# A change to a kernel

A Trainium2 kernel in raw Bass. Each change is traced through the code before it is run; then its result is given, and at the end why.

## The inputs

From the reference program:

~~~python
D_MODEL = 2048
BATCH = 1
SEQ = 256
DEPTH = 1
N_MIXERS = 2
N_META = 16
CONV_WIDTH = 31
HEAD_DIM = 64
N_HEADS = D_MODEL // HEAD_DIM
N_KV_HEADS = N_HEADS // 8
GROUP = N_HEADS // N_KV_HEADS
WINDOW = 128
BLOCK = 128
N_BUCKETS = 32
MAX_DISTANCE = 128
D_FF = ((8 * D_MODEL + 3 * 256 - 1) // (3 * 256)) * 256
QKV_WIDTH = (N_HEADS + 2 * N_KV_HEADS) * HEAD_DIM
RMS_EPS = 1e-6
LN_EPS = 1e-5
NEG_INF = -1e30
CHUNK = 64
CONV_WIDTH_2 = 1024
CONV_K = 3
SGU_WIDTH = 1024
SGU_HEADS = 8
SGU_HEAD_DIM = SGU_WIDTH // SGU_HEADS
SGU_BLOCK = 128
N_BRANCH = 2
IN_COLS = 3 * CONV_WIDTH_2 + 2 * SGU_WIDTH + N_BRANCH * D_MODEL
N_GROUPS = 4
EXPERTS_PER_GROUP = 4
N_EXPERTS = N_GROUPS * EXPERTS_PER_GROUP
TOP_K_INNER = 2
D_EXPERT = D_MODEL // 4
EPS = 1e-6
_drawn_inputs = setup_inputs
def setup_inputs(seed=0):
    out = dict(first_inputs(seed))
    for name, value in second_inputs(seed + 1).items():
        if name != "x":
            out[name + "_2"] = value
    return out
def setup_inputs(seed=0):
    import zlib
    import numpy as np
    out = dict(_drawn_inputs(seed))
    spreads = {}
    factors = {'norm_ffn_post': 3.191,
     'norm_mix_g_2': 3.529,
     'sgu_ln_g_2': 8.0,
     'sgu_ln_b_2': 29.941,
     'sgu_b_s_2': 6.987,
     'norm_ffn_g_2': 4.716,
     'b_router_group_2': 4.571,
     'b_router_expert_2': 64.0,
     'norm_final_g_2': 7.892}
    for name, (base, spread) in spreads.items():
        noise = np.random.default_rng([zlib.crc32(name.encode()), seed]).standard_normal(out[name].shape)
        drawn = base * np.exp(spread * noise) if base else spread * noise
        out[name] = jnp.asarray(drawn.astype(out[name].dtype))
    for name, factor in factors.items():
        out[name] = (out[name] * factor).astype(out[name].dtype)
    return out
~~~

## The kernel

This version passes the check below. Parts that the changes do not touch are left out, as marked.

~~~python
from contextlib import ExitStack, contextmanager
import concourse.bass as bass
from concourse import mybir
ALU = mybir.AluOpType
ACT = mybir.ActivationFunctionType
AX_X = mybir.AxisListType.X
F32 = mybir.dt.float32
F32R = mybir.dt.float32r
BF16 = mybir.dt.bfloat16
I32 = mybir.dt.int32
P = 128
PANEL = 2048
# ... lines 13 to 25 left out
    before = [t.k for t, _ in counted]
# ... lines 27 to 41 left out
):
# ... lines 43 to 48 left out
    NC = D // BANK
# ... lines 50 to 79 left out
    G = UP + 2 * CT
    MOE = G + KT
# ... lines 82 to 88 left out
    with ctx:
# ... lines 90 to 114 left out
        st = sb("st", [P, 96])
# ... lines 116 to 161 left out
        EPS_AT, LN_EPS_AT, WARM = 88, 89, 90
# ... lines 163 to 169 left out
        FIRST_ROWS, FIRST_TURN = (4, 5, 6, 7), (3, 1, 2, 4)
# ... lines 171 to 295 left out
        def _(sp):
# ... lines 297 to 312 left out
            def first_panel(s):
                m, g = divmod(s, 2)
                panel(0, s, columns(w_in, g * D + m * P), P, first=True)
            first_panel(0)
            first_panel(1)
# ... lines 318 to 323 left out
            first_panel(2)
            first_panel(3)
# ... lines 326 to 392 left out
            with sp.Fori(0, GROUPS) as g:
                job(g * JOB + MOE, g * PER)
# ... lines 395 to 397 left out
            with sp.If(extra > GROUPS):
                job(MOE + GROUPS * JOB, over * PER)
# ... lines 400 to 407 left out
        def _(pool):
# ... lines 409 to 413 left out
            pool.affine_select(out=ident[:, :], in_=ident[:, :], compare_op=ALU.not_equal, fill=1.0, base=0,
# ... lines 415 to 453 left out
            pool.affine_select(out=wsT[:, 0, :], in_=wsT[:, 0, :], compare_op=ALU.is_gt, fill=0.0, base=0,
# ... lines 455 to 472 left out
        def _(a):
            own = Tally(act_own)
            fn = nc.scalar.activation
            def hi(n, s):
                if not (isinstance(n, int) and n + s < 2):
                    a.wait_ge(mm_done, n + (s - 1))
                a.wait_ge(raw_in[s % RING], n * 4 + (16 * (s // RING) + 16))
                fn(whi[:, s % 2, :], raw[:, s % RING, :], ACT.Copy).then_inc(hi_ready, 1)
            def expert_hi(n, s):
                a.wait_ge(whi_used, n + (s - 1 - MOE))
                a.wait_ge(lo_ready, n + (s - 1 - B))
                a.wait_ge(raw_in[s % RING], n * 4 + (16 * (s // RING) + 16))
                fn(whi[:, s % 2, :], raw[:, s % RING, :], ACT.Copy).then_inc(hi_ready, 1)
            def root(src, dst, scale, eps):
                fn(dst, src, ACT.Sqrt, bias=eps, scale=scale).then_inc(root_ready, 1)
            def warm(q):
                fn(st[:, WARM + q:WARM + q + 1], st[:, EPS_AT:EPS_AT + 1], ACT.Sqrt)
# ... lines 490 to 504 left out
            root(st[:, SS:SS + 3], st[:, RT:RT + 3], 1.0 / D, st[:, EPS_AT:EPS_AT + 1])
            a.wait_ge(vec_ready, 1)
            for k in range(KT):
                if k == 2:
                    hi(0, 0)
                if k == 10:
                    hi(0, 1)
# ... lines 512 to 514 left out
            def a_group(g):
                for s in range(4):
# ... lines 517 to 519 left out
                    hi(g * 4, s + 2)
                    if s % 2:
                        fn(sgA[:, m, :], ps[:, 4 + s, 0:TM], ACT.Sigmoid,
# ... lines 523 to 545 left out
            def silu_tile(j, s):
                a.wait_ge(z_ready, j + (s + 1))
                a.wait_ge(u_ready, j + (s - 1 + 2))
                fn(sg[:, s % 2, :], xs[:, s % 2, :], ACT.Sigmoid).then_inc(zs_ready, 1)
# ... lines 550 to 565 left out
            def b_group(j, last=False):
                for s in range(4):
                    if not (last and s >= 2):
                        hi(j + B, s + 2)
# ... lines 570 to 577 left out
            def post(q, n):
                warm(q)
                for b in range(TOK * NC):
# ... lines 581 to 585 left out
                    if b in (NC, TOK * NC - 1):
                        u = b // NC - (b == NC)
                        a.wait_ge(var_ready, 3 + 2 * q + u + 1)
                        bias = st[:, BIAS2 + u:BIAS2 + u + 1] if q else st[:, EPS_AT:EPS_AT + 1]
                        root(st[:, SS + u:SS + u + 1], st[:, RT + u:RT + u + 1], 1.0 / D, bias)
                hi(n, 0)
# ... lines 592 to 594 left out
            def row_roots(q):
                a.wait_ge(ssq_ready, 2 + 10 * q + 10)
                for t in range(TOK):
                    root(st[:, SS + t:SS + t + 1], st[:, RT + t:RT + t + 1], 1.0 / D, st[:, EPS_AT:EPS_AT + 1])
            def pre(ssq_at, added):
                for t in range(TOK):
# ... lines 601 to 603 left out
                    root(st[:, SS + t:SS + t + 1], st[:, RT + t:RT + t + 1], 1.0 / D, st[:, EPS_AT:EPS_AT + 1])
            def turn(count, gain, bank, n, panels):
                for k in range(KT):
                    if k in panels:
                        hi(n, panels[k])
# ... lines 609 to 615 left out
            hi(C, 2)
# ... lines 617 to 621 left out
            def c_group(g, first=False):
                for s in range(4):
                    a.wait_ge(mm_done, g * 4 + (C + s + 1))
                    half(g * 4 + F_C, s, 4 + s)
                    if not (first and s == 0):
                        hi(g * 4 + C, s + 2)
                    if s % 2:
                        a.wait_ge(feat_free, g * 4 + (F_C + s + 4))
                        a.wait_ge(hid_ready, g * 2 + (s // 2 + 2 - 1))
                        fn(sg[:, s // 2, :], xs[:, s // 2, :], ACT.Sigmoid).then_inc(sig_c, 1)
# ... lines 632 to 634 left out
            def rows(n0, src, step, count, ready):
                def group(j, last=False):
                    for s in range(4):
                        if not (last and s >= 2):
                            hi(j + n0, s + 2)
# ... lines 640 to 652 left out
            for q in range(1, 8):
                hi(ZV, q + 2)
# ... lines 655 to 658 left out
            def v_sigmoids(bs):
                for b in bs:
                    a.wait_ge(varg, b + 1)
                    fn(vscr[:, b * BANK:(b + 1) * BANK], vscr[:, b * BANK:(b + 1) * BANK], ACT.Sigmoid).then_inc(vsig, 1)
            def halves(n0, f0, j, first=False):
                for s in range(4):
                    a.wait_ge(mm_done, j + (n0 + s + 1))
                    half(j + f0, s, 4 + s)
                    hi(j + n0, s + 2)
# ... lines 668 to 670 left out
            for t in range(TOK):
                a.wait_ge(var_ready, 7 + t + 1)
                fn(st[:, RT + t:RT + t + 1], st[:, MV + 2 * t + 1:MV + 2 * t + 2], ACT.Sqrt, bias=st[:, EPS_AT:EPS_AT + 1]).then_inc(root_ready, 1)
# ... lines 674 to 677 left out
            with a.Fori(0, (CT) // 4) as r:
                j = r * 4
                for s in range(4):
# ... lines 681 to 683 left out
                    hi(j + U, s + 2)
# ... lines 685 to 687 left out
                    fn(sg[:, s % 2, :], sg[:, s % 2, :], ACT.Sigmoid).then_inc(usig, 1)
            a.sem_inc(gate_ready, 2)
            def gt_group(j, last=False):
                for s in range(4):
# ... lines 692 to 695 left out
                    if not (last and s == 3):
                        hi(j + GT, s + 2)
                    fn(tile_of(tiles, j, s), xs[:, s % 2, :], ACT.Sigmoid).then_inc(gate_ready, 1)
# ... lines 699 to 702 left out
            for q in range(4):
# ... lines 704 to 708 left out
                if q == 1:
                    hi(UP, 1)
            with a.Fori(0, (2 * CT) // 4) as r:
                j = r * 4
                for s in range(4):
# ... lines 714 to 716 left out
                    hi(j + UP, s + 2)
# ... lines 718 to 720 left out
            def g_group(j, last=False):
                for s in range(4):
                    if not (last and s >= 2):
                        hi(j + G, s + 2)
# ... lines 725 to 734 left out
            def row_root(t):
                a.wait_ge(rsum_ready, t + 1)
                root(st[:, SS + t:SS + t + 1], st[:, RT + t:RT + t + 1], 1.0 / D, st[:, EPS_AT:EPS_AT + 1])
# ... lines 738 to 747 left out
            def token_hi(q):
                for t in range(TOK):
                    a.wait_ge(xn_ready, t * NC + q + 1)
                    a.wait_ge(rscale_ready, t + 1)
                    fn(tH[:, t, q * BANK:(q + 1) * BANK], tmp[:, t, q * BANK:(q + 1) * BANK], ACT.Copy,
                       scale=st[:, RS + t:RS + t + 1]).then_inc(thi_ready, 1)
# ... lines 754 to 757 left out
            def gathered_hi(count, q, bank=None):
                b = 3 - 2 * (q % 2) if bank is None else bank
                a.wait_ge(rows_turned, count + (q + 1))
                fn(xg[:, 0, 4 * q:4 * q + 4, :].rearrange("p k c -> p (k c)"), ps[:, b, :], ACT.Copy).then_inc(xg_hi, 1)
            def turned_hi(count, dst):
                a.wait_ge(hid_turned, count)
                fn(dst[:, 0, :, :].rearrange("p k c -> p (k c)"), ps[:, 2, :], ACT.Copy).then_inc(hT_hi, 1)
            def result_hi(count=None):
                for c in range(NC):
                    if count is not None and c < NC - 1:
                        a.wait_ge(y_full, count + c + 1)
                    elif count is not None:
                        a.wait_ge(mm_done, jobs * JOB + MOE)
                    fn(yh[:, 0, c * BANK:(c + 1) * BANK], ps[:, 4 + c, :], ACT.Copy).then_inc(y_hi, 1)
            def silu_gate(done):
                a.wait_ge(mm_done, done)
                fn(gsl, ps[:, 0, :], ACT.Sigmoid).then_inc(sig_g, 1)
            def job_rest(jb, n):
                a.wait_ge(slot_done, jb + 1)
                fn(SelT, ps[:, 3, 0:2 * P].rearrange("p (t c) -> p t c", t=TOK), ACT.Copy).then_inc(selT_ready, 1)
                fn(st[:, SLOTW:SLOTW + PER], ps[:, 3, 2 * P:2 * P + PER], ACT.Copy).then_inc(selT_ready, 1)
                def gate_up(n, s0, turn_at):
                    for q in range(6):
                        expert_hi(n, s0 + q)
                    turned_hi(turn_at, hT)
                    silu_gate(n + (s0 + 4))
                    expert_hi(n, s0 + 6)
                    expert_hi(n, s0 + 7)
                with a.Fori(0, PER - 2) as e:
                    gate_up(n + e * 12, 8, jb * PER + e + 1)
                    for r in range(4):
                        expert_hi(n + e * 12, 16 + r)
                gate_up(n, JOB - 16, jb * PER + PER - 1)
                expert_hi(n, JOB - 8)
                gathered(jb * 4 + 4, 0)
                expert_hi(n, JOB - 7)
                gathered(jb * 4 + 4, 1)
                expert_hi(n, JOB - 6)
                gathered_hi(jb * 4 + 4, 0)
                gathered(jb * 4 + 4, 2)
                expert_hi(n, JOB - 5)
                turned_hi(jb * PER + PER, hT_last)
                gathered_hi(jb * 4 + 4, 1)
                expert_hi(n, JOB - 4)
                gathered(jb * 4 + 4, 3)
                gathered_hi(jb * 4 + 4, 2)
                expert_hi(n, JOB - 3)
# ... lines 805 to 834 stand in the diff
            a.wait_ge(jobs_ready, 1)
            jobs = nc.scalar.value_load(sti[0:1, 0:1], min_val=GROUPS, max_val=GROUPS + 1)
            with a.Fori(1, jobs) as jb:
                n = jb * JOB + MOE
                hi(n, 0)
                hi(n, 1)
                result_hi()
                for q in range(2, 6):
                    expert_hi(n, q)
                silu_gate(n + 4)
                expert_hi(n, 6)
                expert_hi(n, 7)
                job_rest(jb, n)
            warm(5)
            result_hi(jobs * (NC - 1))
            for c in range(NC):
                for t in range(TOK):
                    a.wait_ge(fin_added, 2 * c + t + 1)
                    fn(raw[:, c, t * BANK:(t + 1) * BANK], h[:, t, c * BANK:(c + 1) * BANK], ACT.Square,
                       accum_out=st[:, SSQ + NC * t + c:SSQ + NC * t + c + 1]).then_inc(fin_sq, 1)
            a.wait_ge(fin_sum, 2)
            for t in range(TOK):
                root(st[:, SS + t:SS + t + 1], st[:, RT + t:RT + t + 1], 1.0 / D, st[:, EPS_AT:EPS_AT + 1])
            a.wait_ge(fin_scale, 2)
            for c in range(NC):
                a.wait_ge(fin_gained, c + 1)
                tc = tmp[:, 1, c * BANK:(c + 1) * BANK]
                fn(tc, tc, ACT.Copy, scale=st[:, RS + 1:RS + 2]).then_inc(fin_t1, 1)
        @block.vector
        def _(v):
            own = Tally(dve_own)
            V = nc.vector
            def lo(n, s):
                v.wait_ge(hi_ready, n + (s + 1))
                V.tensor_tensor(wlo[:, s % 2, :], raw[:, s % RING, :], whi[:, s % 2, :], ALU.subtract).then_inc(lo_ready, 1)
            def expert_lo(n, s):
                v.wait_ge(mm_done, n + (s - 1))
                lo(n, s)
            def flat(x3):
                return x3.rearrange("p k c -> p (k c)")
            def tile_of(t, j, s):
                if isinstance(j, int):
                    return t[:, j + s, :]
                return t[:, ds(j + s, 1), :].rearrange("p a c -> p (a c)")
            V.memset(st[:, 0:EPS_AT], 0.0).then_inc(var_ready, 1)
            V.memset(st[:, EPS_AT:EPS_AT + 1], RMS_EPS).then_inc(var_ready, 1)
# ... lines 881 to 1137 left out
            def ch_group(g, between=()):
                for s in range(4):
# ... lines 1140 to 1142 left out
                    if between:
                        between[s]()
# ... lines 1145 to 1246 left out
            def row_add(t, c):
                if t * NC + c < TOK * NC - 1:
                    v.wait_ge(tok_done, 14 + t * NC + c + 1)
                else:
                    v.wait_ge(mm_done, MOE)
# ... lines 1252 to 1271 left out
            def token_lo(q):
                for t in range(TOK):
                    v.wait_ge(thi_ready, q * TOK + t + 1)
                    V.scalar_tensor_tensor(out=tL[:, t, q * BANK:(q + 1) * BANK], in0=tmp[:, t, q * BANK:(q + 1) * BANK],
                                           scalar=st[:, RS + t:RS + t + 1], in1=tH[:, t, q * BANK:(q + 1) * BANK],
                                           op0=ALU.mult, op1=ALU.subtract).then_inc(tlo_ready, 1)
# ... lines 1278 to 1295 left out
            gate = cols(8).rearrange("p (t c) -> p t c", t=TOK)
            pg = cols(2)
            zz = cols(2)
            rank = cols(2)
            inlow = cols(2)
            slot = cols(TOK * (GROUPS + 2)).rearrange("p (t c) -> p t c", t=TOK)
            ovf = cols(4)
            num = cols(4)
            jf = cols(2)
            low = cols(2)
            pick = cols(TOK * EXPERTS).rearrange("p (t g e) -> p t g e", t=TOK, g=GROUPS)
            assert at[0] <= 512 and OHG == TOK * NL + 2 + 16 and GATE == OHG + 32
            dg = st[:, 56:64].rearrange("p (t c) -> p t c", t=TOK)
            eg = st[:, 64:72].rearrange("p (t c) -> p t c", t=TOK)
            d1 = st[:, 72:80].rearrange("p (t c) -> p t c", t=TOK)
            e1 = st[:, 80:88].rearrange("p (t c) -> p t c", t=TOK)
            def bc(x2, n):
                return x2.rearrange("p (t a) -> p t a", a=1).to_broadcast([P, TOK, n])
            for i in range(GROUPS):
                V.memset(pri[:, :, i], float(GROUPS - i))
                V.memset(num[:, i:i + 1], float(i))
            V.memset(slot[:, :, GROUPS + 1], 0.0)
            def first_max(oh, d):
                step(V.tensor_scalar(eq, d, 0.0, None, ALU.is_equal))
                step(V.tensor_tensor(eq, eq, pri, ALU.mult))
                step(V.reduce_max(mx, eq, AX_X))
                step(V.tensor_tensor(oh, eq, bc(mx, 4), ALU.is_equal))
            def select(jb):
                for t in range(TOK):
                    V.tensor_scalar(Sel[:, t, :], iota, slot[:, t, ds(jb, 1)], None, ALU.is_equal).then_inc(sel_ready, 1)
            v.wait_ge(tri_ready, 2)
            own.mark(V.tensor_copy(iota, iota.bitcast(I32)))
            v.wait_ge(bias_in, 32)
            v.wait_ge(rscale_ready, 2)
            v.wait_ge(logits_done, 1)
            for t in range(TOK):
                own.mark(V.scalar_tensor_tensor(out=lg[:, t, :], in0=ps[:, t, 0:NL], scalar=st[:, RS + t:RS + t + 1], in1=brow[:, :],
                                                op0=ALU.mult, op1=ALU.add))
            own.wait(v)
            step(V.reduce_max(mx, lg[:, :, 0:GROUPS], AX_X))
            V.tensor_tensor(dg, lg[:, :, 0:GROUPS], bc(mx, 4), ALU.subtract).then_inc(r_shift, 1)
            v.wait_ge(r_shift, 1)
# ... lines 1338 to 1343 stand in the diff
            step(V.tensor_tensor(eq, ohg, rk, ALU.mult))
            step(V.reduce_sum(rank, eq, AX_X))
            step(V.tensor_scalar(inlow, rank, float(P), None, ALU.is_lt))
            step(V.tensor_scalar(rank, rank, 1.0, None, ALU.add))
            step(V.tensor_tensor(low, inlow, rank, ALU.mult))
            step(V.tensor_tensor(slot[:, :, 0:GROUPS], ohg, bc(low, GROUPS), ALU.mult))
            select(0)
            def overflow():
                step(V.tensor_tensor(low, rank, low, ALU.subtract))
                step(V.tensor_scalar(zz, inlow, float(P), float(-P), ALU.mult, ALU.add))
                step(V.tensor_tensor(slot[:, :, GROUPS], low, zz, ALU.add))
                step(V.reduce_sum(jf[:, 0:1], ovf, AX_X))
                step(V.tensor_scalar(jf[:, 0:1], jf[:, 0:1], float(GROUPS), None, ALU.add))
                step(V.tensor_tensor(ovf, ovf, num, ALU.mult))
                step(V.reduce_sum(jf[:, 1:2], ovf, AX_X))
                V.tensor_copy(sti[:, :], jf).then_inc(jobs_ready, 1)
            def chosen_logits():
                le = lg[:, :, GROUPS:GROUPS + EXPERTS].rearrange("p t (g e) -> p t g e", e=PER)
                og = ohg.rearrange("p t (g a) -> p t g a", a=1).to_broadcast([P, TOK, GROUPS, PER])
                step(V.tensor_tensor(pick, le, og, ALU.mult))
                step(V.reduce_sum(sel, pick.rearrange("p t g e -> p t e g"), AX_X))
# ... lines 1365 to 1372 stand in the diff
                first_max(oh2, sel)
                step(V.tensor_tensor(oh1, oh1, oh2, ALU.add))
            def chosen_gates():
                v.wait_ge(r_exp, 2)
                step(V.tensor_tensor(gate, oh1, e1, ALU.mult))
                step(V.reduce_sum(zz, gate, AX_X))
                step(V.reduce_sum(pg, eg, AX_X))
                step(V.tensor_tensor(zz, zz, pg, ALU.mult))
                step(V.reciprocal(zz, zz))
                V.tensor_tensor(gate, gate, bc(zz, 4), ALU.mult).then_inc(gates_done, 1)
            def gathered_lo(count, q, bank=None):
                v.wait_ge(xg_hi, count + (q + 1))
                b = 3 - 2 * (q % 2) if bank is None else bank
                V.tensor_tensor(flat(xg[:, 1, 4 * q:4 * q + 4, :]), ps[:, b, :], flat(xg[:, 0, 4 * q:4 * q + 4, :]),
                                ALU.subtract).then_inc(xg_lo, 1)
            def turned_lo(count, dst):
                v.wait_ge(hT_hi, count)
                V.tensor_tensor(flat(dst[:, 1, :, :]), ps[:, 2, :], flat(dst[:, 0, :, :]), ALU.subtract).then_inc(hT_lo, 1)
            def result_lo(count, chunks=range(NC)):
                for c in chunks:
                    v.wait_ge(y_hi, count + (c + 1))
                    V.tensor_tensor(yh[:, 1, c * BANK:(c + 1) * BANK], ps[:, 4 + c, :], yh[:, 0, c * BANK:(c + 1) * BANK],
                                    ALU.subtract).then_inc(y_lo, 1)
            def take(t, count, chunks=range(NC), bank=4):
                for c in chunks:
                    v.wait_ge(scat_done, count + (NC * t + c + 1))
                    hc = h[:, t, c * BANK:(c + 1) * BANK]
                    V.tensor_tensor(hc, hc, ps[:, bank + c, :], ALU.add).then_inc(add_done, 1)
            def silu_gate(count):
                v.wait_ge(sig_g, count)
                V.tensor_tensor(gsl, gsl, ps[:, 0, :], ALU.mult).then_inc(gsl_ready, 1)
            def hidden(n, last, weight, count):
                v.wait_ge(mm_done, n + last)
# ... lines 1406 to 1412 stand in the diff
                def gate_up(n, s0, count, turn_at):
                    for q in range(1, 6):
                        expert_lo(n, s0 + q)
                    turned_lo(turn_at, hT)
                    silu_gate(count)
                    expert_lo(n, s0 + 6)
                    expert_lo(n, s0 + 7)
                with v.Fori(0, PER - 2) as e:
                    gate_up(n + e * 12, 8, jb * PER + e + 2, jb * PER + e + 1)
                    expert_lo(n + e * 12, 16)
                    expert_lo(n + e * 12, 17)
                    hidden(n + e * 12, 16, e + (SLOTW + 1), jb * PER + e + 2)
# ... lines 1425 to 1430 stand in the diff
                expert_lo(n, JOB - 7)
                expert_lo(n, JOB - 6)
                gathered_lo(jb * 4 + 4, 0)
                expert_lo(n, JOB - 5)
                turned_lo(jb * PER + PER, hT_last)
                gathered_lo(jb * 4 + 4, 1)
                expert_lo(n, JOB - 4)
                gathered_lo(jb * 4 + 4, 2)
                expert_lo(n, JOB - 3)
# ... lines 1440 to 1467 stand in the diff
            with v.Fori(1, jobs) as jb:
                n = jb * JOB + MOE
                lo(n, 0)
                result_lo(jb * 4, (0, 1))
                lo(n, 1)
                result_lo(jb * 4, (2, 3))
                expert_lo(n, 2)
                take(0, jb * 8, (0,))
                expert_lo(n, 3)
                take(0, jb * 8, (1, 2))
                expert_lo(n, 4)
                take(0, jb * 8, (3,))
                expert_lo(n, 5)
                silu_gate(jb * PER + 1)
                take(1, jb * 8, (0,))
                expert_lo(n, 6)
                take(1, jb * 8, (1, 2))
                expert_lo(n, 7)
                take(1, jb * 8, (3,))
                expert_lo(n, 8)
                job_rest(jb, n)
            result_lo(jobs * 4, (0, 1))
            for c in range(NC):
                for t in range(TOK):
                    v.wait_ge(fin_scat, 2 * c + t + 1)
                    hc = h[:, t, c * BANK:(c + 1) * BANK]
                    V.tensor_tensor(hc, hc, ps[:, 4 * (1 - t) + c, :], ALU.add).then_inc(fin_added, 1)
                if c + 2 < NC:
                    result_lo(jobs * 4, (c + 2,))
            v.wait_ge(fin_sq, TOK * NC)
            for t in range(TOK):
                V.reduce_sum(st[:, SS + t:SS + t + 1], st[:, SSQ + NC * t:SSQ + NC * (t + 1)], AX_X).then_inc(fin_sum, 1)
            for t in range(TOK):
                v.wait_ge(root_ready, 14 + t + 1)
                V.reciprocal(st[:, RS + t:RS + t + 1], st[:, RT + t:RT + t + 1]).then_inc(fin_scale, 1)
            v.wait_ge(fin_scale, 1)
            v.wait_ge(gain_in, 112)
            for c in range(NC):
                V.scalar_tensor_tensor(out=tmp[:, 0, c * BANK:(c + 1) * BANK], in0=h[:, 0, c * BANK:(c + 1) * BANK],
                                       scalar=st[:, RS:RS + 1], in1=gB[:, c * BANK:(c + 1) * BANK],
                                       op0=ALU.mult, op1=ALU.mult).then_inc(fin_t0, 1)
        @block.tensor
        def _(pe):
# ... lines 1511 to 1649 left out
            def last_row_pair(n, step, between=None):
# ... lines 1651 to 1666 left out
                for c in range(NC):
# ... lines 1668 to 1674 left out
                    if between:
                        between(c)
            def row_stage(n0, step, count, between=None):
# ... lines 1678 to 1683 left out
                last_row_pair(n0 + count - 4, step + count - 4, between)
# ... lines 1685 to 1809 left out
            feature_stage(GT, F_E + GT - CH, 2 * KT)
            def up_group(j, arrival=None):
                for s in range(4):
                    for b in range(2):
                        i = feature_panel(j + UP, s, j * 2 + (F_UP + 2 * s + b + 1), 4 + (2 * s + b) % 4,
                                          k0=(s % 2) * CT, count=CT, part=b, width=2 * P,
                                          arrival=arrival if s < 2 and b == 0 else None)
                    i.then_inc(mm_done, 1)
            up_group(0, arrival=lambda k: pe.wait_ge(pair_lo, k // 4 + 1))
            with pe.Fori(1, (2 * CT) // 4) as r:
                up_group(r * 4)
            pe.wait_ge(feat_free, F_END + 4)
            pe.wait_ge(vm_ready, 4)
            for b in range(8):
                open_bank(b)
            NL = GROUPS + EXPERTS
            def turn_tokens(t, c):
                pe.wait_ge(add_done, 16 + t * NC + c + 1)
                for k in range(4):
                    i = tr(ps[:, t * NC + c, k * P:(k + 1) * P], h[:, t, (4 * c + k) * P:(4 * c + k + 1) * P], ident[:, :])
                i.then_inc(tt_turned, 1)
            def logits(t, c):
                pe.wait_ge(tt_ready if t else tt_first, c + 1)
                if t == 0 and c == 0:
                    pe.wait_ge(wr_scaled, 1)
                for k in range(4 * c, 4 * c + 4):
                    i = mm(ps[:, t, 0:NL], tiles[:, k, t * P:(t + 1) * P], wr[:, k, :], start=(k == 0), stop=(k == KT - 1))
                return i
            def first_rows(c):
                turn_tokens(0, c)
                if c >= 2:
                    logits(0, c - 2)
            def fill(count):
                for _ in range(count):
                    mm(ps[:, 3, 0:P], ones[:, :], ones[:, :], start=True, stop=True)
            row_stage(G, S_G, KT, first_rows)
            turn_tokens(1, 0)
            turn_tokens(1, 1)
            turn_tokens(1, 2)
            logits(0, 2)
            turn_tokens(1, 3)
            logits(0, 3)
# ... lines 1852 to 1858 stand in the diff
            tri = wsT[:, 0, :]
            mm(ps[:, 2, 0:4], tri, ohg[:, 0:4], start=True, stop=True)
            mm(ps[:, 2, 4:8], ones[:, :], ohg[:, 0:4], start=True, stop=False)
# ... lines 1862 to 1868 stand in the diff
                    pe.wait_ge(tlo_ready, TOK * (q + 1))
                else:
                    pe.wait_ge(rows_ready, count + q)
                for t in range(TOK):
                    for src in (tH, tL):
                        i = mm(ps[:, bank, :], Sel[:, t, :], src[:, t, q * BANK:(q + 1) * BANK],
                               start=(t == 0 and src is tH), stop=(t == TOK - 1 and src is tL))
                i.then_inc(gath_done, 1)
            def turn_rows(count, q, bank=None):
                pe.wait_ge(rows_ready, count + (q + 1))
                if q >= 2 and bank is None:
                    pe.wait_ge(xg_lo, count + q - 1)
                b = 3 - 2 * (q % 2) if bank is None else bank
                for k in range(4):
                    i = tr(ps[:, b, k * P:(k + 1) * P], tok_rows[:, (4 * q + k) * P:(4 * q + k + 1) * P], ident[:, :])
                i.then_inc(rows_turned, 1)
            def in_panel(n, s, q, bank):
                pe.wait_ge(hi_ready, n + (s + 1))
                for o in range(2):
                    for k in range(4):
                        i = mm(ps[:, bank, :], xg[:, o, 4 * q + k, :], whi[:, s % 2, k * DE:(k + 1) * DE],
                               start=(q == 0 and o == 0 and k == 0), stop=False)
                i.then_inc(whi_used, 1)
                pe.wait_ge(lo_ready, n + (s + 1 - B))
                for k in range(4):
                    i = mm(ps[:, bank, :], xg[:, 0, 4 * q + k, :], wlo[:, s % 2, k * DE:(k + 1) * DE],
                           start=False, stop=(q == 3 and k == 3))
                i.then_inc(mm_done, 1)
            def expert_in(n, s0, bank):
                for q in range(4):
                    in_panel(n, s0 + q, q, bank)
            def down_panel(n, s, r, src):
                def banks(o, w):
                    for c in range(NC):
                        i = mm(ps[:, 4 + c, :], src[:, o, r, :], w[:, s % 2, c * BANK:(c + 1) * BANK],
                               start=False, stop=True, skip_group_check=True)
                    return i
                pe.wait_ge(hi_ready, n + (s + 1))
                banks(0, whi)
                banks(1, whi).then_inc(whi_used, 1)
                pe.wait_ge(lo_ready, n + (s + 1 - B))
                banks(0, wlo).then_inc(mm_done, 1)
# ... lines 1911 to 1938 left out
            def slots():
                pe.wait_ge(gates_done, 1)
                for t in range(TOK):
                    tr(ps[:, 3, t * P:(t + 1) * P], Sel[:, t, :].bitcast(F32), ident[:, :])
                for t in range(TOK):
                    i = mm(ps[:, 3, 2 * P:2 * P + PER], Sel[:, t, :].bitcast(F32), gates[:, 4 * t:4 * t + 4],
                           start=(t == 0), stop=(t == TOK - 1))
                i.then_inc(slot_done, 1)
            def job_rest(jb, n):
                def gate_up(n, s0, count):
                    pe.wait_ge(gsl_ready, count)
                    expert_in(n, s0, 0)
                    turn_hidden(count)
                    expert_in(n, s0 + 4, 1)
                for b in range(4, 8):
                    open_bank(b)
                with pe.Fori(0, PER - 2) as e:
                    gate_up(n + e * 12, 8, jb * PER + e + 1)
                    pe.wait_ge(hT_lo, jb * PER + e + 1)
                    for r in range(ET):
                        down_panel(n + e * 12, 16 + r, r, hT)
                pe.wait_ge(gsl_ready, jb * PER + PER - 1)
                expert_in(n, JOB - 16, 0)
                turn_hidden(jb * PER + PER - 1)
                in_panel(n, JOB - 12, 0, 1)
                in_panel(n, JOB - 11, 1, 1)
                in_panel(n, JOB - 10, 2, 1)
                pe.wait_ge(gsl_ready, jb * PER + PER)
                pe.wait_ge(selT_ready, jb * 2 + 2)
                pe.wait_ge(sel_ready, jb * 2 + 4)
                gather(jb * 4 + 4, 0)
                in_panel(n, JOB - 9, 3, 1)
                gather(jb * 4 + 4, 1)
                pe.wait_ge(hT_lo, jb * PER + PER - 1)
                down_panel(n, JOB - 8, 0, hT)
                turn_rows(jb * 4 + 4, 0)
                gather(jb * 4 + 4, 2)
                down_panel(n, JOB - 7, 1, hT)
                turn_hidden(jb * PER + PER)
                turn_rows(jb * 4 + 4, 1)
                down_panel(n, JOB - 6, 2, hT)
                gather(jb * 4 + 4, 3)
                turn_rows(jb * 4 + 4, 2)
                down_panel(n, JOB - 5, 3, hT)
                pe.wait_ge(hT_lo, jb * PER + PER)
                down_panel(n, JOB - 4, 0, hT_last)
                turn_rows(jb * 4 + 4, 3)
                for r in range(1, ET - 1):
                    down_panel(n, JOB - 4 + r, r, hT_last)
                last_down_panel(n, JOB - 1, ET - 1, hT_last)
            pe.wait_ge(tri_ready, 3)
            pe.wait_ge(sel_ready, 2)
            gather(0, 0, FIRST_ROWS[0])
            gather(0, 1, FIRST_ROWS[1])
            turn_rows(0, 0, FIRST_TURN[0])
            gather(0, 2, FIRST_ROWS[2])
            turn_rows(0, 1, FIRST_TURN[1])
            def first_panel(q):
# ... lines 1997 to 2016 stand in the diff
            with pe.Fori(1, jobs) as jb:
                n = jb * JOB + MOE
                pe.wait_ge(xg_hi, jb * 4 + 4)
                pe.wait_ge(xg_lo, jb * 4 + 4)
                in_panel(n, 0, 0, 0)
                in_panel(n, 1, 1, 0)
                scatter_first(jb, 0)
                in_panel(n, 2, 2, 0)
                scatter_first(jb, 1)
                scatter_first(jb, 2)
                in_panel(n, 3, 3, 0)
                scatter_first(jb, 3)
                in_panel(n, 4, 0, 1)
                scatter_second(jb, 0)
                in_panel(n, 5, 1, 1)
                scatter_second(jb, 1)
                scatter_second(jb, 2)
                scatter_second(jb, 3)
                slots()
                in_panel(n, 6, 2, 1)
                in_panel(n, 7, 3, 1)
                pe.wait_ge(add_done, jb * 8 + 24)
                job_rest(jb, n)
            pe.wait_ge(xg_lo, jobs * 4 + 4)
            for c in range(NC):
                pe.wait_ge(y_lo, jobs * 4 + c + 1)
                scatter(0, 4, (c,), fin_scat)
                scatter(1, 0, (c,), fin_scat)
_INS = ['x', 'meta_tokens', 'conv_w_in', 'conv_b_in', 'conv_w_dw', 'conv_b_dw', 'conv_ln_g', 'conv_ln_b',
        'conv_w_out', 'conv_b_out', 'norm_mix_pre', 'norm_mix_post', 'norm_ffn_pre', 'norm_ffn_post',
        'ffn_w_gate', 'ffn_w_up', 'ffn_w_down', 'norm_mix_g_2', 'w_in_2', 'conv_w_2', 'sgu_ln_g_2', 'sgu_ln_b_2',
        'sgu_w_s_2', 'sgu_b_s_2', 'w_up_conv_2', 'w_up_sgu_2', 'w_out_2', 'norm_ffn_g_2', 'w_router_group_2',
        'b_router_group_2', 'w_router_expert_2', 'b_router_expert_2', 'w_exp_gate_2', 'w_exp_up_2',
        'w_exp_down_2', 'norm_final_g_2']
def kernel(**inputs):
    import numpy as np
    import concourse.bacc as bacc
    from concourse.bass_utils import run_bass_kernel_spmd
    nc = bacc.Bacc("TRN2", target_bir_lowering=False, num_devices=1)
    arrays, args = {}, []
    for name in _INS:
# ... lines 2058 to 2064 left out
~~~

## The check

Each version is built for the chip and then run in the instruction-level simulator with its race detector on. The run must end, and the outputs must be finite and agree with the reference within bounds. A version can fail by a data race, a semaphore race, a deadlock, NaN or inf, wrong values, a read of memory that it has not written, or a refusal by the build. The simulator fills memory that was never written with NaN and refuses most reads of bytes that still belong to an earlier tile.

## Change 1, to the kernel above

~~~diff
--- before.py
+++ after.py
@@ -805,30 +805,30 @@
                 expert_hi(n, JOB - 2)
                 gathered_hi(jb * 4 + 4, 3)
                 expert_hi(n, JOB - 1)
-            token_hi(0)
-            token_hi(1)
-            hi(MOE, 0)
-            token_hi(2)
+            for q in range(NC):
+                token_hi(q)
+                if q == 1:
+                    hi(MOE, 0)
             gathered(0, 0, FIRST_ROWS[0])
-            token_hi(3)
             gathered(0, 1, FIRST_ROWS[1])
             gathered_hi(0, 0, FIRST_TURN[0])
-            hi(MOE, 1)
             gathered(0, 2, FIRST_ROWS[2])
             gathered_hi(0, 1, FIRST_TURN[1])
             gathered(0, 3, FIRST_ROWS[3])
+            hi(MOE, 1)
             gathered_hi(0, 2, FIRST_TURN[2])
+            gathered_hi(0, 3, FIRST_TURN[3])
             expert_hi(MOE, 2)
-            gathered_hi(0, 3, FIRST_TURN[3])
             expert_hi(MOE, 3)
             expert_hi(MOE, 4)
+            expert_hi(MOE, 5)
+            silu_gate(MOE + 4)
+            expert_hi(MOE, 6)
             a.wait_ge(r_shift, 1)
             fn(st[:, 64:72], st[:, 56:64], ACT.Exp).then_inc(r_exp, 1)
             a.wait_ge(r_shift, 2)
             fn(st[:, 80:88], st[:, 72:80], ACT.Exp).then_inc(r_exp, 1)
-            expert_hi(MOE, 5)
-            silu_gate(MOE + 4)
-            expert_hi(MOE, 6)
+            fn(st[:, WARM + 5:WARM + 6], st[:, EPS_AT:EPS_AT + 1], ACT.Sigmoid)
             expert_hi(MOE, 7)
             job_rest(0, MOE)
             a.sem_inc(y_hi, NC)
@@ -1338,6 +1338,7 @@
             first_max(ohg, dg)
             v.sem_inc(r_mask, 1)
             token_lo(0)
+            token_lo(1)
             v.wait_ge(rank_done, 1)
             rk = ps[:, 2, 0:8].rearrange("p (t c) -> p t c", t=TOK)
             V.tensor_scalar(ovf, ps[:, 2, 8:12], float(P), None, ALU.is_gt)
@@ -1365,8 +1366,9 @@
                 step(V.reduce_max(mx, sel, AX_X))
                 V.tensor_tensor(d1, sel, bc(mx, 4), ALU.subtract).then_inc(r_shift, 1)
                 v.wait_ge(r_shift, 2)
-            def chosen_experts():
+            def first_expert():
                 first_max(oh1, d1)
+            def second_expert():
                 step(V.scalar_tensor_tensor(out=sel, in0=oh1, scalar=-1e30, in1=d1, op0=ALU.mult, op1=ALU.add))
                 step(V.reduce_max(mx, sel, AX_X))
                 step(V.tensor_tensor(sel, sel, bc(mx, 4), ALU.subtract))
@@ -1406,7 +1408,7 @@
                 v.wait_ge(gsl_ready, count)
                 V.scalar_tensor_tensor(out=hid, in0=ps[:, 1, :], scalar=st[:, ds(weight, 1)],
                                        in1=gsl, op0=ALU.mult, op1=ALU.mult).then_inc(hid_e, 1)
-            def job_rest(jb, n):
+            def job_rest(jb, n, between=None):
                 v.wait_ge(selT_ready, jb * 2 + 2)
                 hidden(n, 8, SLOTW, jb * PER + 1)
                 select(jb + 1)
@@ -1425,6 +1427,8 @@
                     expert_lo(n + e * 12, 18)
                     expert_lo(n + e * 12, 19)
                     expert_lo(n + e * 12, 20)
+                if between:
+                    between()
                 gate_up(n, JOB - 16, jb * PER + PER, jb * PER + PER - 1)
                 expert_lo(n, JOB - 8)
                 hidden(n, JOB - 8, SLOTW + PER - 1, jb * PER + PER)
@@ -1440,28 +1444,27 @@
                 expert_lo(n, JOB - 2)
                 gathered_lo(jb * 4 + 4, 3)
                 expert_lo(n, JOB - 1)
-            token_lo(1)
             token_lo(2)
+            token_lo(3)
             gathered_lo(0, 0, FIRST_TURN[0])
             lo(MOE, 0)
-            token_lo(3)
             gathered_lo(0, 1, FIRST_TURN[1])
             lo(MOE, 1)
             gathered_lo(0, 2, FIRST_TURN[2])
             gathered_lo(0, 3, FIRST_TURN[3])
             expert_lo(MOE, 2)
+            expert_lo(MOE, 3)
             chosen_logits()
-            expert_lo(MOE, 3)
-            chosen_experts()
             expert_lo(MOE, 4)
+            first_expert()
             expert_lo(MOE, 5)
             silu_gate(1)
-            chosen_gates()
             expert_lo(MOE, 6)
+            second_expert()
             expert_lo(MOE, 7)
             expert_lo(MOE, 8)
-            overflow()
-            job_rest(0, MOE)
+            chosen_gates()
+            job_rest(0, MOE, overflow)
             v.sem_inc(y_lo, NC)
             v.wait_ge(jobs_ready, 1)
             jobs = nc.vector.value_load(sti[0:1, 0:1], min_val=GROUPS, max_val=GROUPS + 1)
@@ -1852,7 +1855,7 @@
             for c in range(NC):
                 i = logits(1, c)
             i.then_inc(logits_done, 1)
-            fill(6)
+            fill(4)
             pe.wait_ge(tri_ready, 1)
             pe.wait_ge(r_mask, 1)
             ohg = wk[:, OHG:OHG + 8]
@@ -1862,7 +1865,7 @@
             mm(ps[:, 2, 4:8], tri, ohg[:, 4:8], start=False, stop=True)
             mm(ps[:, 2, 8:12], ones[:, :], ohg[:, 0:4], start=True, stop=False)
             mm(ps[:, 2, 8:12], ones[:, :], ohg[:, 4:8], start=False, stop=True).then_inc(rank_done, 1)
-            fill(6)
+            fill(4)
             gates = wk[:, GATE:GATE + 8]
             def gather(count, q, bank=0):
                 if isinstance(count, int) and count == 0:
@@ -1997,20 +2000,20 @@
                 pe.wait_ge(xg_hi, q + 1)
                 pe.wait_ge(xg_lo, q + 1)
                 in_panel(MOE, q, q, 0)
-            first_panel(0)
             gather(0, 3, FIRST_ROWS[3])
             turn_rows(0, 2, FIRST_TURN[2])
+            first_panel(0)
+            turn_rows(0, 3, FIRST_TURN[3])
             first_panel(1)
-            turn_rows(0, 3, FIRST_TURN[3])
             first_panel(2)
             first_panel(3)
             pe.sem_inc(y_full, NC - 1)
             pe.sem_inc(scat_done, TOK * NC)
             in_panel(MOE, 4, 0, 1)
             in_panel(MOE, 5, 1, 1)
-            slots()
             in_panel(MOE, 6, 2, 1)
             in_panel(MOE, 7, 3, 1)
+            slots()
             job_rest(0, MOE)
             pe.wait_ge(jobs_ready, 1)
             jobs = nc.tensor.value_load(sti[0:1, 0:1], min_val=GROUPS, max_val=GROUPS + 1)
~~~

### Trace

1. Hunks, in the diff's order.
 - ACT start-up: the four `token_hi` calls run before `gathered(0, 0, ...)`. `hi(MOE, 1)` moves behind `gathered(0, 3)`. `gathered_hi(0, 3)` moves ahead of `expert_hi(MOE, 2)`. The two Exp calls (`r_shift`, `r_exp`) move behind `expert_hi(MOE, 6)`, and a Sigmoid into `st` column 95 is added.
 - DVE: `token_lo(1)` moves ahead of `v.wait_ge(rank_done, 1)`.
 - DVE: `chosen_experts` is split into `first_expert` and `second_expert`.
 - DVE: `job_rest` takes `between`, called after the Fori and before the last `gate_up`.
 - DVE start-up: `chosen_logits`, the expert picks and `chosen_gates` move later. `chosen_gates` now follows `expert_lo(MOE, 8)`, and `overflow` runs inside `job_rest`.
 - PE: `fill(6)` becomes `fill(4)` twice (bank 3).
 - PE: `gather(0, 3)` and `turn_rows(0, 2)` run before `first_panel(0)`, `turn_rows(0, 3)` before `first_panel(1)`, and `slots()` after `in_panel(MOE, 7, 3, 1)`.

2. ACT tokens. `token_hi(q)` waits on `xn_ready` (t * NC + q + 1) and `rscale_ready`. The printed DVE code waits for `rscale_ready` 2 before the router arithmetic, so scaling does not depend on routing. The producers of `xn_ready` are left out. Does `hi(MOE, 0)` between tokens 1 and 2 depend on anything later? It waits `mm_done` MOE-1 and a raw load, both belonging to the earlier stage. No cycle appears in the printed lines.

3. `token_lo(1)` waits `thi_ready` 1*2+t+1 = 3, 4. ACT gives 2 per `token_hi`, so `token_hi(1)` reaches 4, with only its own waits ahead of it. The block then waits `rank_done`, which PE gives after `r_mask`; `v.sem_inc(r_mask, 1)` precedes `token_lo(0)`. This closes.

4. PE turns. Bank 2 held the rank results, which DVE reads after `rank_done`; can `turn_rows(0, 2, 2)` overwrite them early? It sits behind `gather(0, 3)`, which waits `tlo_ready` TOK*4 = 8. The last `token_lo(3)` comes after `select(0)` on DVE, and select consumes the slots computed from that bank. The rank reads run through the `step` chain whose body is left out, but `slot` cannot exist without them. The order to `ovf`, an earlier DVE read of bank 2, follows from the queue being FIFO with that chain behind it.

5. `turn_rows(0, 3, 4)` writes bank 4, once filled by `gather(0, 0, 4)`. It waits `rows_ready` 4, and ACT's `gathered` calls run in order 0 to 3, so bank 4 was already copied. `first_panel(0)` waits `xg_hi` 1 and `xg_lo` 1. DVE's `gathered_lo(0, 0)` runs before `lo(MOE, 0)` and needs only `xg_hi` 1. `first_panel(0)` writes bank 0, whose logits DVE read before `rank_done`. The panels close.

6. `hi(MOE, 1)` on ACT is behind `gathered(0, 3)`, which needs PE's `gather(0, 3)`. That is now ahead of `first_panel(0)` on PE. Neither waits for panel 1, so no cycle.

7. Exp calls. ACT reaches `a.wait_ge(r_shift, 2)` after `expert_hi(MOE, 6)`. That call needs `whi_used` MOE+6-1-MOE = 5 and `lo_ready` MOE+5-B, the fifth lo panel of this stage, s = 4. DVE runs `chosen_logits()`, the source of `r_shift` 2, between s = 3 and s = 4. So `r_shift` is 2 by then and ACT proceeds. ACT's `silu_gate(MOE + 4)` needs panels 0 to 3, which DVE supplies. DVE's `silu_gate(1)` gets `sig_g` 1.

8. Next DVE tail: `expert_lo(MOE, 6)`, `second_expert()`, `expert_lo(MOE, 7)`, `expert_lo(MOE, 8)`, `chosen_gates()`. What does panel 8 need? First `v.wait_ge(mm_done, n + (s - 1))` = MOE+7, given by PE's `in_panel(MOE, 6, 2, 1)`, now ahead of `slots()`. Then `v.wait_ge(hi_ready, n + (s + 1))` = MOE+9.

9. Which ACT instruction makes `hi_ready` MOE+9? Each `hi` or `expert_hi` adds one, and panel s of this stage brings it to MOE+s+1. After `expert_hi(MOE, 7)` it is MOE+8. The next is in ACT's `job_rest(0, MOE)`: the Fori's `gate_up(n + e * 12, 8, ...)` with e = 0, q = 0, i.e. `expert_hi(n, 8)`. But `job_rest` begins with `a.wait_ge(slot_done, jb + 1)`, so `slot_done` 1 is required first.

10. Who gives `slot_done` 1? Only `i.then_inc(slot_done, 1)` in PE's `slots()`, whose first line is `pe.wait_ge(gates_done, 1)`. And `gates_done` is incremented by the last line of DVE's `chosen_gates()`: `.then_inc(gates_done, 1)`. In the new order that call stands behind `expert_lo(MOE, 8)` on the same in-order DVE queue.

11. The loop is therefore complete. DVE waits at `hi_ready` MOE+9. ACT waits at `slot_done` 1. PE, having finished panel 7, waits at `gates_done` 1. DVE cannot reach the instruction that raises it. Could an extra credit rescue it? The printed `sem_inc` calls touch `y_hi`, `y_lo`, `y_full`, `scat_done`, `gate_ready` and `r_mask`, none of these three. In the earlier order `chosen_gates()` stood before `expert_lo(MOE, 6)`, needing only `r_exp` 2, which ACT then gave before `expert_hi(MOE, 5)`; that is why the same panel 8 wait was harmless.

12. Remaining places. `overflow` moved into `job_rest` raises `jobs_ready` before the last `gate_up`, and all printed waiters on it come after their own job 0, so it would be fine. Its reads of `rank`, `low`, `inlow`, `ovf` matter: `second_expert` and `chosen_gates` write none of those, and `overflow` rewrites `zz` only after `gate` used it. The added Sigmoid reads column 88 and writes column 95 = WARM+5, which is also the column `warm(5)` writes later on the same engine; nothing printed reads it. `fill(4)` only shortens padding in bank 3.

13. Weighing: no earlier race or bad value shows in the printed lines, and the three-engine wait in steps 8 to 11 holds on every schedule, since it depends only on program order and counts. The forecast is a hang in job 0, with DVE, ACT and PE waiting on `hi_ready`, `slot_done` and `gates_done`.

Verdict before the run: it deadlocks (chance of passing: 2 in 100).

### Result

The version deadlocked.

~~~text
DeadlockException: Deadlock detected!
simulate(): machine quiescent with 38 timeline(s) still parked — deadlock:
  core 0 I-10256: parked on SemWait { wait: SyncWait { sync_type: semaphore, id: 183, ant_name: Some("gates_done"), wait_mode: sem_ge_imm, wait_value: Some(1), wait_reg: None }, receive_overhead_ns: 29 }
  core 0 I-1154: parked on SemWait { wait: SyncWait { sync_type: semaphore, id: 212, ant_name: Some("fin_added"), wait_mode: sem_ge_imm, wait_value: Some(2), wait_reg: None }, receive_overhead_ns: 35 }
[cut]
~~~

## Trying a fix

Steps 9 to 11 found it: I-10256, parked on `gates_done` 1, is PE's wait in `slots()`. `fin_added` 2 is ACT's closing wait, merely downstream; the rest is cut. `chosen_gates()` must precede `expert_lo(MOE, 8)`, while staying behind `expert_lo(MOE, 7)`, which panel 7 needs.

~~~diff
--- before.py
+++ after.py
@@ -1463,6 +1463,6 @@
             second_expert()
             expert_lo(MOE, 7)
+            chosen_gates()
             expert_lo(MOE, 8)
-            chosen_gates()
             job_rest(0, MOE, overflow)
             v.sem_inc(y_lo, NC)
~~~

`chosen_gates()` then needs only `r_exp` 2, which ACT gives before `expert_hi(MOE, 7)`. PE gets `lo_ready` for panel 7 first, then `gates_done` 1, so `slots()` releases ACT and panel 8. No count or space changes. The remaining risk is a fault in the moved `overflow` or the reordered turns that the hang hid, perhaps through a left-out waiter on `jobs_ready`; the printed lines show none. Chance of passing: 88 in 100.

The patched version passed the check.

The patch cures the fault, giving up only the place behind panel 8; no chip ran it, and no run tested a hunk alone. "while staying behind `expert_lo(MOE, 7)`" is no need: following `second_expert()` would do, since `r_exp` 2 waits for no lo panel past s = 4. "`fin_added` 2 is ACT's closing wait" is false: ACT stands at `slot_done` and would ask 1 first; likely a left-out queue waits there.

## Why change 1 failed

On an in-order queue, a wait placed ahead of a producer must not need that producer, even through other engines. The rule comes from the code: semaphore counts plus program order. Before the change the producer stood ahead of `expert_lo(MOE, 6)`, so panel 8's wait could not hold it back. The Trainium skill's page on debugging hangs names an unsatisfiable set of semaphore waits as a cause, so a chip would hang too (not run).

The trace in hindsight. The forecast was right. Steps 8 to 10 decided it, and step 11 closed the loop with the counts MOE+9, 1 and 1; recounted, they hold.

The result settles PE's wait directly; the DVE and ACT ends of the loop follow from the code.

Step 2 rested on left-out producers of `xn_ready`, and step 4 on the unseen body of `step` for the bank 2 reads. Step 2 is also wrong that both waits of `hi(MOE, 0)` belong to the earlier stage: `mm_done` MOE-1 does, but the raw load is that of the expert stage's own first panel, and the lines that issue it are left out. The patched version, which keeps the rest of the change, shows no fault there under the simulator, which settles nothing about the chip. The trace named no second fault, and the run showed none.

To carry over. When a producer such as `chosen_gates()` is moved behind a wait on an in-order queue, follow that wait's count to the instruction that raises it, including every wait that stands ahead of that instruction on its own queue, and check that none needs the moved producer.
